# A change to a kernel

A Trainium2 kernel in Tile for eight cores. Each change is traced through the code before it is run; then its result is given, and at the end why.

## The inputs

From the reference program:

~~~python
D_MODEL = 2048
BATCH = 1
SEQ = 256
DEPTH = 2
N_A_LAYERS = DEPTH // 2
N_B_LAYERS = DEPTH - N_A_LAYERS
BLK = 128
ROPE_THETA = 500000.0
NORM_EPS = 1e-6
A_HEAD_DIM = 128
A_HEADS = D_MODEL // A_HEAD_DIM
A_ROT_DIM = A_HEAD_DIM // 4
A_GROUPS = ((128, 1), (512, 4), (2048, 16))
N_A_GROUPS = len(A_GROUPS)
A_GROUP_WIDTH = A_HEADS * A_HEAD_DIM
B_HEADS = D_MODEL // 128
B_NOPE_DIM = 128
B_ROPE_DIM = 64
B_V_DIM = 128
B_Q_LORA = 512
B_KV_LORA = 512
FFN_HIDDEN = -(-(8 * D_MODEL) // (3 * 256)) * 256
kernel_name = 'yoco_dilated_mla_hybrid'
_drawn_inputs = setup_float32
def setup_float32(seed: int = 0) -> dict:
    key = jax.random.key(0)
    ks = jax.random.split(key, 16)
    def w(k, shape, fan_in):
        return jax.random.normal(k, shape, jnp.float32) * fan_in ** -0.5
    def gain(k, shape):
        return 1.0 + 0.02 * jax.random.normal(k, shape, jnp.float32)
    a_cols = N_A_GROUPS * 3 * A_GROUP_WIDTH
    return {
        'x': jax.random.normal(ks[0], (BATCH, SEQ, D_MODEL), jnp.float32),
        'attn_norm_g': gain(ks[1], (DEPTH, D_MODEL)),
        'ffn_norm_g': gain(ks[2], (DEPTH, D_MODEL)),
        'a_w_qkv': w(ks[3], (N_A_LAYERS, D_MODEL, a_cols), D_MODEL),
        'a_w_o': w(ks[4], (N_A_LAYERS, A_GROUP_WIDTH, D_MODEL), A_GROUP_WIDTH),
        'kv_norm_g': gain(ks[5], (D_MODEL,)),
        'b_w_kv_a': w(ks[6], (D_MODEL, B_KV_LORA + B_ROPE_DIM), D_MODEL),
        'b_kv_a_norm_g': gain(ks[7], (B_KV_LORA,)),
        'b_w_kv_b': w(ks[8], (B_KV_LORA, B_HEADS * (B_NOPE_DIM + B_V_DIM)), B_KV_LORA),
        'b_w_q_a': w(ks[9], (N_B_LAYERS, D_MODEL, B_Q_LORA), D_MODEL),
        'b_q_a_norm_g': gain(ks[10], (N_B_LAYERS, B_Q_LORA)),
        'b_w_q_b': w(ks[11], (N_B_LAYERS, B_Q_LORA, B_HEADS * (B_NOPE_DIM + B_ROPE_DIM)), B_Q_LORA),
        'b_w_o': w(ks[12], (N_B_LAYERS, B_HEADS * B_V_DIM, D_MODEL), B_HEADS * B_V_DIM),
        'ffn_w_gu': w(ks[13], (DEPTH, D_MODEL, 2 * FFN_HIDDEN), D_MODEL),
        'ffn_w_down': w(ks[14], (DEPTH, FFN_HIDDEN, D_MODEL), FFN_HIDDEN),
        'final_norm_g': gain(ks[15], (D_MODEL,)),
    }
def setup_float32(seed=0):
    import zlib
    import numpy as np
    out = dict(_drawn_inputs(seed))
    spreads = {}
    factors = {'attn_norm_g': 6.712,
     'ffn_norm_g': 2.72,
     'kv_norm_g': 8.0,
     'b_kv_a_norm_g': 8.0,
     'b_q_a_norm_g': 8.0,
     'final_norm_g': 2.747}
    for name, (base, spread) in spreads.items():
        noise = np.random.default_rng([zlib.crc32(name.encode()), seed]).standard_normal(out[name].shape)
        drawn = base * np.exp(spread * noise) if base else spread * noise
        out[name] = __import__('jax').numpy.asarray(drawn.astype(out[name].dtype))
    for name, factor in factors.items():
        out[name] = (out[name] * factor).astype(out[name].dtype)
    return out
def setup_inputs():
    return {k: jnp.asarray(v).astype(jnp.bfloat16) for k, v in setup_float32(0).items()}
~~~

## The kernel

This version passes the check below. Parts that the changes do not touch are left out, as marked.

~~~python
import ml_dtypes
import numpy as np
import concourse.bass as bass
from concourse import mybir
ALL = ("core_a", "core_b", "hbm")
DT = mybir.dt
F32, F32R, BF16, FP16, U16 = DT.float32, DT.float32r, DT.bfloat16, DT.float16, DT.uint16
ACTF = mybir.ActivationFunctionType
ALU = mybir.AluOpType
AX = mybir.AxisListType
EPS = 1e-6
D = 2048
HID = 704
NEG = -1e30
# ... lines 15 to 29 left out
def _tables():
# ... lines 31 to 40 left out
    rope = np.concatenate([ropea, ropeb], 1).reshape(2, 128, 192).transpose(1, 0, 2)
    q = np.arange(256)[:, None]
    k = np.arange(256)[None, :]
    ms = [(k <= q) & (q - k <= 128), (k <= q) & ((q - k) % 4 == 0), (k <= q) & ((q - k) % 16 == 0)]
    ms = [np.where(m, 0.0, NEG).astype(np.float32) for m in ms]
# ... lines 46 to 48 left out
    masks = np.concatenate([m0, m1], 1)
    return np.ascontiguousarray(rope), np.ascontiguousarray(masks).astype(ml_dtypes.bfloat16)
def kernel(tc, ins, outs):
    nc = tc.nc
    out = outs[0]
    V, S, G, T = nc.vector, nc.scalar, nc.gpsimd, nc.tensor
    pid = nc.sync.partition_id()
    pidv = nc.vector.partition_id()
    rope_np, mask_np = _tables()
    rope_d = nc.inline_tensor(rope_np, name="rope_c")
    mask_d = nc.inline_tensor(mask_np, name="mask_c")
    x = ins["x"]
    from contextlib import ExitStack
    ET = mybir.EngineType
    with ExitStack() as es:
        cp = es.enter_context(tc.sbuf_pool(name="const", bufs=1))
        pm = es.enter_context(tc.psum_pool(name="pm", bufs=1))
        n_ps = [0]
        def ps(shape, dtype=F32, tag="mm"):
            n_ps[0] += 1
            return pm.tile(shape, dtype, name=f"{tag}{n_ps[0]}", tag=tag, bufs=4)
        def st(shape, dtype, name, **kw):
            return cp.tile(shape, dtype, name=name, **kw)
        def k1(shape, dtype, name):
            return st(shape, dtype, name, tag="k1", bufs=6)
        def k2(shape, dtype, name):
# ... lines 75 to 81 stand in the diff
        def ring(name, uses=1):
            i = free_slots.pop(0)
            slot_of[name], refs[name] = i, uses
            return rp.tile([128, 1536], U16, name=name, offset=i * 3072)
        def used(name):
            refs[name] -= 1
            if refs[name] == 0:
                free_slots.append(slot_of[name])
                pump()
        queue = []
        arr = {}
        dma = [1500.0]
        def pump():
            while queue and queue[0][0]():
                queue.pop(0)[1]()
# ... lines 97 to 101 left out
        clock = [0.0]
# ... lines 103 to 146 left out
        def pe(cols):
            return ("pe", cols * 0.513)
        def w(ns):
            return ("w", ns)
        def rel(tag, n=1):
            live[tag] -= n
        recvP = [st([128, 8 * 258], U16, f"recvP{t}") for t in range(2)]
        recvQ = [st([128, 8 * 258], U16, f"recvQ{t}") for t in range(2)]
        def rview(tile, w_):
            return tile[:, : 8 * w_].rearrange("p (r f) -> p r f", r=8)
        loads = []
        def ld(out_, in_, limit=None, key=None):
            n = 2
            for d in out_.shape:
                n *= d
            dma[0] = max(dma[0], clock[0] + 1500) + n / 330.0
            if key is not None:
                arr[key] = dma[0]
            i = nc.sync.dma_start(out=out_, in_=in_)
            if limit is not None and len(loads) >= limit:
# ... lines 167 to 172 stand in the diff
        identf = st([128, 128], F32, "identf")
        G.memset(identf[:], 0.0)
        G.affine_select(out=identf[:], in_=identf[:], compare_op=ALU.not_equal, fill=1.0, base=0, pattern=[[-1, 128]], channel_multiplier=1)
        identb = st([128, 128], BF16, "identb")
        V.tensor_copy(identb[:], identf[:])
        identh = st([128, 128], FP16, "identh")
        V.tensor_copy(identh[:], identf[:])
        mhalf = st([128, 2], F32, "mhalf")
        V.memset(mhalf[:], -0.5)
        onesb = st([128, 1], BF16, "onesb")
        V.memset(onesb[:], 1.0)
        grow = st([32, 128], BF16, "grow")
        nc.scalar.dma_start(out=grow[0:16, :], in_=ins["attn_norm_g"][0, :].rearrange("(c p) -> c p", p=128))
        xb = [recvQ[t][:, 0:D].bitcast(BF16) for t in range(2)]
        junk = [recvP[t][:, 0:D].bitcast(BF16) for t in range(2)]
        ld(xb[0][:, 0:1024], x[0, 0:128, 0:1024])
        ld(xb[0][:, 1024:2048], x[0, 0:128, 1024:2048])
        gf = st([128, 32], F32, "gf")
        G_FFN, G_KV, G_C, G_A1 = 16, 20, 22, 30
        wq = ins["a_w_qkv"][0].rearrange("(k p) (j c) -> p k j c", p=128, j=9)
        wst, wr = {}, {}
        wst_live = [0]
        def load_qkv(g, k):
            if k % 2 == 0:
                wst[g, k] = wst[g, k + 1] = ring(f"wst{g}_{k // 2}", 2)
                wst_live[0] += 1
            w_ = wst[g, k][:, (k % 2) * 768:(k % 2 + 1) * 768].bitcast(BF16)
            ld(w_.rearrange("p (j c) -> p j c", j=3), wq[:, k, g * 3:g * 3 + 3, bass.ds(pid * 256, 256)], key=("w", g, k))
        for k in range(4):
# ... lines 202 to 220 stand in the diff
        wo_src = [ins[n][0].rearrange("(h p) c -> p h c", p=128) for n in ("a_w_o", "b_w_o")]
        gu_src = [ins["ffn_w_gu"][l].rearrange("(k p) (j c) -> p k j c", p=128, j=2) for l in range(2)]
        def load_wo(l, q):
            n = 6 if q < 2 else 4
            w_ = ring(f"wo{l}{q}", 2)[:, 0:n * 256].bitcast(BF16).rearrange("p (h c) -> p h c", h=n)
            ld(w_, wo_src[l][:, 6 * q:6 * q + n, :], LIM, key=("wo", l, q))
            wo[l].append(w_)
        def load_gu(l, k):
            w_ = ring(f"gu{l}_{k}", 2)[:, 0:2 * HID].bitcast(BF16).rearrange("p (j c) -> p j c", j=2)
            ld(w_, gu_src[l][:, k, :, bass.ds(pid * HID, HID)], LIM, key=("gu", l, k))
            gu[l].append(w_)
# ... lines 232 to 241 stand in the diff
            return dn[l][n * 2 + j // 3][:kk, j % 3, :]
        xr_t = [ring(f"xr{i}") for i in range(6)]
        def xr(c, t):
            v = xr_t[c // 3][:].bitcast(F32R).rearrange("p (a b) -> p a b", a=3)
# ... lines 246 to 262 stand in the diff
            V.tensor_scalar_add(ss[:], ss[:], EPS)
            G.tensor_tensor(out=rstdx[t][:], in0=ss[:], in1=mhalf[:, 0:1], op=ALU.pow)
            V.tensor_scalar_mul(rstdxs[t][:], rstdx[t][:], SCALE_A)
        hT = [[st([128, 2, 128], F32, f"h{l}T{t}") for t in range(2)] for l in range(2)]
        gsel = st([128, 1], F32, "gsel")
# ... lines 268 to 282 stand in the diff
                for b in range(2):
                    T.transpose(p[:, b, :], xo[:, t, b * 128:(b + 1) * 128], identb[:])
                V.tensor_copy(hT[0][t][:], p[:])
                rel("c")
                yield pe(256)
            arr["h0",] = clock[0]
        qT, kT, vA = {}, {}, {}
        for g in range(3):
            kT[g] = k2([128, 2, 256], F32, f"kT{g}")
            for t in range(2):
                qT[g, t] = k1([128, 2, 128], F32, f"qT{g}{t}")
                vA[g, t] = h5([128, 256], FP16, f"vA{g}{t}")
        def rope_apply(src, nh, hd, cosw, sinw, tmpname, dst, eng=None):
            e = eng or V
            h = hd // 2
            t1 = st([128, nh, hd], F32, tmpname + "a", tag=tmpname + "a", bufs=2)
            t2 = st([128, nh, hd], F32, tmpname + "b", tag=tmpname + "b", bufs=2)
            e.tensor_mul(t1[:], src, cosw.unsqueeze(1).to_broadcast([128, nh, hd]))
            e.tensor_mul(t2[:, :, 0:h], src[:, :, h:hd], sinw[:, 0:h].unsqueeze(1).to_broadcast([128, nh, h]))
# ... lines 302 to 312 stand in the diff
                w_ = wst[g, k][:, (k % 2) * 768:(k % 2 + 1) * 768].bitcast(BF16)
                e = (0, 1, 0, 2)[k % 4]
                if e == 2:
                    G.tensor_copy(r, w_)
                elif e == 1:
                    S.activation(out=r, in_=w_, func=ACTF.Copy)
                else:
                    V.tensor_copy(r, w_)
                wr[g, k] = r
                if k % 2 == 1:
                    wst_live[0] -= 1
                used(f"wst{g}_{k // 2}")
        def qkv_mm(g, k, t, pq, pv):
            r = wr[g, k]
            T.matmul(pq[:], lhsT=xr(k, t), rhs=r[:, 0:512], start=k == 0, stop=k == 15)
            T.matmul(pv[:], lhsT=xr(k, t), rhs=r[:, 512:768], start=k == 0, stop=k == 15)
# ... lines 329 to 335 stand in the diff
        def qkv_out(g, t, pq, pv):
            qk = k2([128, 4, 128], F32, f"qk{g}{t}")
            S.activation(out=qk[:, 0:2, :], in_=pq[:, 0:256].rearrange("p (a b) -> p a b", a=2), func=ACTF.Copy, scale=rstdxs[t][:])
            V.tensor_scalar_mul(qk[:, 2:4, :], pq[:, 256:512].rearrange("p (a b) -> p a b", a=2), rstdx[t][:])
            S.activation(out=vA[g, t][:], in_=pv[:], func=ACTF.Copy, scale=rstdx[t][:])
            rel("mm", 2)
            rope_apply(qk[:, :, 0:32], 4, 32, rope[:, t, 0:32], rope[:, t, 32:64], "ropa", qk[:, :, 0:32])
            yield w(2000)
            yield "c", 1
            p = ps([128, 4, 128], F32, "c")
            for j in range(4):
                T.transpose(p[:, j, :], qk[:, j, :], identf[:])
            S.copy(qT[g, t][:], p[:, 0:2, :])
            V.tensor_copy(kT[g][:, :, t * 128:(t + 1) * 128], p[:, 2:4, :])
            rel("c")
            yield pe(1024)
            if t == 0:
                if g == 0:
                    yield "c", 2
                    for h in range(2):
                        scA[h] = ps([128, 512], F32, "c")
                        T.matmul(scA[h][:, 0:384], lhsT=identb[:], rhs=masks[:, 0:384], start=True, stop=False)
# ... lines 358 to 365 left out
        def gather(dst, src, w_):
# ... lines 367 to 369 left out
            cc.remote_dma_broadcast_einops(rview(dst, w_), src, remote_sem=sem, repeat="R p f -> S p R f")
            cc.wait_inc(sem, 16, acquire=[dst[:]])
        def alltoall(dst, src, w_):
# ... lines 373 to 375 left out
            cc.remote_dma_broadcast_einops(rview(dst, w_), src, remote_sem=sem, rearrange="R p S f -> S p R f")
            cc.wait_inc(sem, 16, acquire=[dst[:]])
        XW = 2600
        def softmax(scs, n, name):
            nm = st([128, 2], F32, name + "m", tag="nm", bufs=4)
            for i, (sc, _) in enumerate(scs):
# ... lines 382 to 385 left out
            pr = st([128, 768], FP16, name + "p", tag="prob", bufs=2)
            l = st([128, 2], F32, name + "l", tag="l", bufs=4)
            o = 0
            for i, (sc, wd) in enumerate(scs):
                S.activation(out=pr[:, o:o + wd], in_=sc, func=ACTF.Exp, bias=m, scale=1.0, accum_out=l[:, i:i + 1])
                o += wd
            return pr, l
        def softmax2(pr, l, n, parts, name):
            if parts == 2:
                V.tensor_tensor(out=l[:, 0:1], in0=l[:, 0:1], in1=l[:, 1:2], op=ALU.add)
            rl = st([128, 1], F32, name + "r", tag="rl", bufs=4)
            V.reciprocal(rl[:], l[:, 0:1])
# ... lines 398 to 404 stand in the diff
            pT = st([128, 6, 128], FP16, name, tag="pT", bufs=2)
            if cp_:
                V.tensor_copy(pT[:, :nb, :], pt[:, :nb, :])
            else:
                S.copy(pT[:, :nb, :], pt[:, :nb, :])
            return pT
        def attnA0():
            sm = [softmax([(scA[h][:, 0:384], 384)], 384, f"A0{h}") for h in range(2)]
# ... lines 413 to 436 stand in the diff
                sa, sb = ps([128, 512], F32, "c"), ps([128, 256], F32, "c")
                T.matmul(sa[:], lhsT=identb[:], rhs=masks[:, 512:1024], start=True, stop=False)
                T.matmul(sb[:], lhsT=identb[:], rhs=masks[:, 1024:1280], start=True, stop=False)
                yield pe(768)
                for g in range(3):
                    o = sa[:, g * 256:(g + 1) * 256] if g < 2 else sb[:]
                    T.matmul(o, lhsT=qT[g, 1][:, h, :], rhs=kT[g][:, h, :], start=False, stop=g >= 1)
                    yield pe(1024)
                sm = softmax([(sa[:], 512), (sb[:], 256)], 768, f"A1{h}")
# ... lines 446 to 475 stand in the diff
                    T.matmul(pb, lhsT=wo[l][hd // 6][:, hd % 6, b * 128:(b + 1) * 128], rhs=rv[:, hd // 2, (hd % 2) * 128:(hd % 2 + 1) * 128], start=hd == 0, stop=hd == 15)
# ... lines 477 to 492 stand in the diff
            s = st([128, 1], F32, name + "s", tag="rs_s", bufs=4)
            V.reduce_sum(out=s[:], in_=rv.bitcast(F32).rearrange("p r f -> p (r f)"), axis=AX.X)
            return s
        ISPLIT = ((0, 384), (384, 704))
        def ffn(l, t, src, dst):
            yield "prio", 1
            rv = rview(src, 258)
            s = part_sum(rv[:, :, 256:258], f"f{l}{t}")
            r = st([128, 4], F32, f"fr{l}{t}", tag="fr", bufs=4)
            G.tensor_tensor(out=r[:, 0:1], in0=s[:], in1=mhalf[:, 0:1], op=ALU.pow)
            act = k2([128, HID], FP16, f"act{l}{t}")
            aT = k2([128, 6, 128], FP16, f"aT{l}{t}")
            part = st([128, 8, 256], U16, f"part{l}{t}", tag=f"part{t}", bufs=1)
# ... lines 506 to 518 stand in the diff
                pg, pu = ps([128, 512]), ps([128, 512])
                for k in range(16):
                    lhsT = rv[:, k // 2, (k % 2) * 128:(k % 2 + 1) * 128].bitcast(FP16)
                    yield "ld", ("gu", l, k)
                    w_ = gu[l][k]
                    T.matmul(pg[:, :n], lhsT=lhsT, rhs=w_[:, 0, c0:c1], start=k == 0, stop=k == 15)
                    T.matmul(pu[:, :n], lhsT=lhsT, rhs=w_[:, 1, c0:c1], start=k == 0, stop=k == 15)
                    if i == 1:
                        used(f"gu{l}_{k}")
                    yield pe(2 * n)
                    if i == 0 and k == 3:
                        V.tensor_scalar_mul(r[:, 1:2], r[:, 0:1], 0.5)
                        V.tensor_tensor(out=r[:, 2:3], in0=r[:, 0:1], in1=r[:, 1:2], op=ALU.mult)
                    if i == 1 and k == 6:
                        yield "c", 1
                        transp(0, 3)
                        rel("c")
                        yield pe(384)
                th = k2([128, 384], F32, f"th{l}{t}{i}")
                S.activation(out=th[:, :n], in_=pg[:, :n], func=ACTF.Tanh, scale=r[:, 1:2])
                V.scalar_tensor_tensor(out=th[:, :n], in0=th[:, :n], scalar=1.0, in1=pg[:, :n], op0=ALU.add, op1=ALU.mult)
                V.scalar_tensor_tensor(out=act[:, c0:c1], in0=th[:, :n], scalar=r[:, 2:3], in1=pu[:, :n], op0=ALU.mult, op1=ALU.mult)
                rel("mm", 2)
            def evac(n, p):
                o = part[:, 2 * n:2 * n + 2, :].bitcast(FP16)
                pv_ = p[:].rearrange("p (a b) -> p a b", a=2)
                if n == 3:
                    S.copy(o[:, 0:1, :], pv_[:, 0:1, :])
                    V.tensor_copy(o[:, 1:2, :], pv_[:, 1:2, :])
                elif n % 2 == 0:
                    S.copy(o, pv_)
                else:
                    V.tensor_copy(o, pv_)
                rel("mm")
            def dmm(p, n, j0, j1):
# ... lines 554 to 560 stand in the diff
                    yield pe(512)
            yield "mm", 2
            pn_ = [ps([128, 512]) for _ in range(2)]
# ... lines 564 to 567 left out
            rel("c")
            yield pe(384)
            yield "mm", 1
            p2 = ps([128, 512])
            yield from dmm(p2, 2, 0, 3)
# ... lines 573 to 575 left out
            yield from dmm(p2, 2, 3, 6)
            evac(2, p2)
            yield "mm", 1
            p3 = ps([128, 512])
# ... lines 580 to 587 left out
        def b_latent(t, src):
            rv = rview(src, 256).bitcast(FP16)
            h = k1([128, 2, 128], F32, f"h2T{t}")
            lat["h2", t] = h
# ... lines 592 to 621 stand in the diff
            S.copy(pay[:, :, 128:136].bitcast(FP16), p[:, 320:384].rearrange("p (a b) -> p a b", a=8))
            V.tensor_scalar_add(pay[:, :, 136:138].bitcast(F32), p[:, 256:257].unsqueeze(1).to_broadcast([128, 8, 1]), EPS / 8)
# ... lines 624 to 654 stand in the diff
            V.tensor_tensor(out=rh[:, 2:3], in0=rh[:, 0:1], in1=rh[:, 0:1], op=ALU.mult)
            yield w(XW)
        kTB = st([128, 2, 256], FP16, "kTB")
        kpT = st([64, 256], FP16, "kpT")
        vB, qTB, qpT = {}, {}, {}
        def b_qkv(t):
            rv = rview(recvP[t], 138)
            rh = rstdh[t]
            sc = st([128, 2], F32, f"bsc{t}", tag="bsc", bufs=2)
            V.reduce_sum(out=sc[:], in_=rv[:, :, 136:138].bitcast(F32).rearrange("p (a r) f -> p a (r f)", a=2), axis=AX.X)
            V.tensor_scalar(out=sc[:], in0=sc[:], scalar1=rh[:, 2:3], scalar2=EPS, op0=ALU.mult, op1=ALU.add)
            G.tensor_tensor(out=sc[:], in0=sc[:], in1=mhalf[:], op=ALU.pow)
            V.tensor_tensor(out=sc[:], in0=sc[:], in1=rh[:, 0:2], op=ALU.mult)
            kpf = st([128, 1, 64], F32, f"kpf{t}", tag="kpf", bufs=2)
            G.tensor_copy(kpf[:, 0, :].rearrange("p (a b) -> p a b", a=8), rv[:, :, 128:136].bitcast(FP16))
            kp = st([128, 1, 64], FP16, f"kp{t}", tag="kp", bufs=2)
            rope_apply(kpf[:], 1, 64, rope[:, t, 64:128], rope[:, t, 128:192], "ropk", kp[:], eng=G)
            yield "ld", ("qb",)
            yield "c", 2
            pkv, pq = ps([128, 512], F32, "c"), ps([128, 512], F32, "c")
            for r in range(4):
                T.matmul(pq[:, 0:384], lhsT=rv[:, 4 + r, 0:128].bitcast(FP16), rhs=small["qb"][:, r, :], start=r == 0, stop=r == 3)
# ... lines 677 to 708 left out
            S.copy(kTB[:, :, t * 128:(t + 1) * 128], p[:, 2:4, :])
            S.copy(kpT[:, t * 128:(t + 1) * 128], p[:64, 6, :])
            V.tensor_copy(qTB[t][:], p[:, 0:2, :])
            V.tensor_copy(qpT[t][:], p[:64, 4:6, :])
            rel("c")
            yield pe(256)
            yield w(800)
        def attnB(t):
            so = st([128, 256], U16, f"soB{t}", tag=f"so{t}", bufs=1)
            n = 128 * (t + 1)
            yield "c", 2
            pns, scs, sms = [], [], []
            mk = masks[:, 384:512] if t == 0 else masks[:, 512 + 768:512 + 1024]
            for h in range(2):
                sc = ps([128, 512], F32, "c")
                T.matmul(sc[:, :n], lhsT=identb[:], rhs=mk, start=True, stop=False)
                T.matmul(sc[:, :n], lhsT=qTB[t][:, h, :], rhs=kTB[:, h, :n], start=False, stop=False)
                T.matmul(sc[:, :n], lhsT=qpT[t][:, h, :], rhs=kpT[:, :n], start=False, stop=True)
                yield pe(3 * n)
                sms.append(softmax([(sc[:, :n], n)], n, f"B{t}{h}"))
            rel("c", 2)
# ... lines 730 to 757 stand in the diff
                T.matmul(p[:], lhsT=identh[:], rhs=rv[:, r, :], start=False, stop=r == 7)
            yield pe(2560)
            pay = st([128, 258], U16, f"pay9{t}", tag=f"payh{t}", bufs=1)
            ss = st([128, 1], F32, f"ssf{t}", tag="ssf", bufs=2)
            jk = h5([128, 256], BF16, f"jk{t}")
            S.activation(out=jk[:], in_=p[:], func=ACTF.Square, scale=D ** -0.5, accum_out=ss[:])
            V.tensor_tensor(out=pay[:, 0:256].bitcast(FP16), in0=p[:], in1=gfin[:], op=ALU.mult)
            V.tensor_scalar_add(pay[:, 256:258].bitcast(F32), ss[:], EPS / 8)
            rel("c")
            yield w(900)
            gather(recvP[t], pay[:], 258)
            yield w(XW)
            rv = rview(recvP[t], 258)
            s = part_sum(rv[:, :, 256:258], f"fo{t}")
            r = st([128, 1], F32, f"for{t}", tag="for", bufs=2)
            G.tensor_tensor(out=r[:], in0=s[:], in1=mhalf[:, 0:1], op=ALU.pow)
            ob = st([128, 8, 256], BF16, f"ob{t}", tag=f"part{t}", bufs=1)
            V.tensor_scalar_mul(ob[:, 0:5, :], rv[:, 0:5, 0:256].bitcast(FP16), r[:])
            S.activation(out=ob[:, 5:8, :], in_=rv[:, 5:8, 0:256].bitcast(FP16), func=ACTF.Copy, scale=r[:])
            nc.sync.dma_start(out=out[0, t * 128:(t + 1) * 128, 0:1280], in_=ob[:, 0:5, :].rearrange("p a b -> p (a b)"))
            nc.scalar.dma_start(out=out[0, t * 128:(t + 1) * 128, 1280:2048], in_=ob[:, 5:8, :].rearrange("p a b -> p (a b)"))
        def program(t):
# ... lines 780 to 786 left out
            yield from out_proj(0, t, recvP[t], hT[0][t], hT[1][t], G_FFN, recvQ[t])
# ... lines 788 to 796 left out
        def qkv_stream():
            yield "prio", 1
            yield w(3000)
# ... lines 800 to 817 stand in the diff
                    x_stats(0)
                if k == 12:
# ... lines 820 to 826 stand in the diff
            spawn(late_consts(), 3)
            for g in range(1, 3):
# ... lines 829 to 835 stand in the diff
                yield "mm", 2
                a = ps([128, 512]), ps([128, 256])
                for k in range(16):
                    yield from qkv_step(g, k, 1, a)
                spawn(qkv_out(g, 1, *a), 1)
            for i in range(6):
                used(f"xr{i}")
        small = {}
        def load_small(name, n, src, b):
            small[name] = ring(name, 1 if name.endswith("_") else 2)[:, 0:n].bitcast(BF16).rearrange("p (b c) -> p b c", b=b)
            ld(small[name], src.rearrange("(b p) c -> p b c", p=128), LIM, key=(name,))
        def can_wst(k):
            return lambda: free_slots and (k % 2 == 1 or wst_live[0] < 5)
        def can_w():
            return len(free_slots) > 48 - conv_i[0]
        def qpush(f, *a):
            queue.append((can_w, lambda: f(*a)))
# ... lines 853 to 858 stand in the diff
            qpush(load_wo, 0, q)
        for k in range(16):
            qpush(load_gu, 0, k)
# ... lines 862 to 864 left out
        qpush(load_small, "kva_", 1152, ins["b_w_kv_a"][:, :], 2)
        qpush(load_small, "qa_", 1024, ins["b_w_q_a"][0], 2)
        def prescale():
            small["kva"] = kva = ring("kva", 2)[:, 0:1152].bitcast(FP16).rearrange("p (b c) -> p b c", b=2)
            small["qa"] = qa = ring("qa", 2)[:, 0:1024].bitcast(FP16).rearrange("p (b c) -> p b c", b=2)
            spawn(prescale_run(kva, qa), -1)
        def prescale_run(kva, qa):
# ... lines 872 to 879 stand in the diff
        queue.append((lambda: len(free_slots) >= 2 and ("qa_",) in arr, prescale))
        qpush(load_small, "kvb0", 1024, ins["b_w_kv_b"][0:256, :], 2)
        qpush(load_small, "kvb1", 1024, ins["b_w_kv_b"][256:512, :], 2)
        qpush(load_small, "qb", 1536, ins["b_w_q_b"][0], 4)
# ... lines 884 to 895 left out
~~~

## The check

Each version is built for the chip and then run in the instruction-level simulator with its race detector on. The run must end, and the outputs must be finite and agree with the reference within bounds. A version can fail by a data race, a semaphore race, a deadlock, NaN or inf, wrong values, a read of memory that it has not written, or a refusal by the build. The simulator fills memory that was never written with NaN and refuses most reads of bytes that still belong to an earlier tile. Tile gives a tile its slot at its first write; tiles of one tag take their slots in the order in which the code first writes them, while other ready work may be reordered; a deadlock over slots is found when the kernel is built.

## Change 1, to the kernel above

~~~diff
--- before.py
+++ after.py
@@ -75,7 +75,7 @@
             return st(shape, dtype, name, tag="k2", bufs=6)
         def h5(shape, dtype, name):
             return st(shape, dtype, name, tag="h5", bufs=8)
-        NRING = 40
+        NRING = 41
         rp = es.enter_context(tc.sbuf_pool(name="ring", bufs=1))
         free_slots = list(range(NRING))
         refs, slot_of = {}, {}
@@ -167,6 +167,13 @@
                 tc.add_manual_dep(i.ins, loads[-limit].ins.name, mybir.DependencyInfo(mybir.DependencyClass.Sync, mybir.DependencyReason.DATA), reason="bounded queue")
             loads.append(i)
         es.enter_context(tc.manual_schedule(engines={ET.PE, ET.Activation, ET.DVE, ET.Pool, ET.SP}))
+        wz = st([128, 256], BF16, "wz")
+        V.memset(wz[:], 0.0)
+        def warm_pe(n):
+            p = ps([128, 512], F32, "c")
+            for _ in range(n):
+                T.matmul(p[:, 0:256], lhsT=wz[:, 0:128], rhs=wz[:], start=True, stop=True)
+        warm_pe(12)
         warm = st([128, 1], F32, "warm")
         V.memset(warm[:], 0.0)
         S.activation(out=warm[:], in_=warm[:], func=ACTF.Exp)
@@ -202,19 +209,14 @@
             load_qkv(0, k)
         for c in range(2):
             ld(xb[1][:, c * 1024:(c + 1) * 1024], x[0, 128:256, c * 1024:(c + 1) * 1024])
-        nc.scalar.dma_start(out=grow[16:18, :], in_=ins["ffn_norm_g"][0, :].rearrange("(c p) -> c p", p=128))
-        nc.scalar.dma_start(out=grow[18:20, :], in_=ins["ffn_norm_g"][1, :].rearrange("(c p) -> c p", p=128))
-        nc.scalar.dma_start(out=grow[20:22, :], in_=ins["kv_norm_g"][:].rearrange("(c p) -> c p", p=128))
-        nc.scalar.dma_start(out=grow[22:26, :], in_=ins["b_kv_a_norm_g"][:].rearrange("(c p) -> c p", p=128))
-        nc.scalar.dma_start(out=grow[26:30, :], in_=ins["b_q_a_norm_g"][0, :].rearrange("(c p) -> c p", p=128))
-        nc.sync.dma_start(out=grow[30:32, :], in_=ins["attn_norm_g"][1, bass.ds(pid * 256, 256)].rearrange("(c p) -> c p", p=128))
         for k in range(4, 10):
             load_qkv(0, k)
         rope = st([128, 2, 192], F32, "rope")
-        ld(rope[:], rope_d[:, :, :])
         masks = st([128, 512 + 1024], BF16, "masks")
-        ld(masks[:], mask_d[:, :])
-        LIM = 4
+        def table_loads():
+            ld(rope[:], rope_d[:, :, :], key=("tab",))
+            ld(masks[:], mask_d[:, :])
+        LIM = 3
         wo = [[], []]
         gu = [[], []]
         dn = [[], []]
@@ -232,10 +234,10 @@
         def load_dn(l, n, a):
             src = ins["ffn_w_down"][l]
             w_ = ring(f"dn{l}{n}{a}", 2)[:].bitcast(BF16).rearrange("p (j c) -> p j c", j=3)
-            m = 3 - a
+            m = 3 - 2 * a
             ld(w_[:, 0:m, :], src[a * 384:a * 384 + m * 128, n * 512:(n + 1) * 512].rearrange("(j p) c -> p j c", p=128), LIM)
             if a == 1:
-                ld(w_[:64, 2, :], src[640:704, n * 512:(n + 1) * 512], LIM)
+                ld(w_[:96, 1:3, :], src[512:704, n * 512:(n + 1) * 512].rearrange("(j p) c -> p j c", p=96), LIM)
             arr["dn", l, n, a] = dma[0]
             dn[l].append(w_)
         def dnw(l, j, n, kk):
@@ -246,17 +248,19 @@
             return v[:, c % 3, t * 128:(t + 1) * 128]
         rstdx = [st([128, 1], F32, f"rstdx{t}") for t in range(2)]
         rstdxs = [st([128, 1], F32, f"rstdxs{t}") for t in range(2)]
-        def x_transpose(t):
-            for c4 in range(4):
-                p = ps([128, 4, 128], BF16, "c")
-                for c in range(4):
-                    T.transpose(p[:, c, :], xb[t][:, (c4 * 4 + c) * 128:(c4 * 4 + c + 1) * 128], identb[:])
-                for c in range(4):
-                    cc_ = c4 * 4 + c
-                    if c % 2 == 0:
+        def x_transpose(t, tiles):
+            for i in tiles:
+                n = 3 if i < 5 else 1
+                p = ps([128, 3, 128], BF16, "c")
+                for c in range(n):
+                    T.transpose(p[:, c, :], xb[t][:, (i * 3 + c) * 128:(i * 3 + c + 1) * 128], identb[:])
+                if i % 2 == 0:
+                    o = xr_t[i][:].bitcast(F32R).rearrange("p (a b) -> p a b", a=3)[:, 0:n, t * 128:(t + 1) * 128]
+                    V.tensor_tensor(out=o, in0=p[:, 0:n, :], in1=gf[:, 3 * i:3 * i + n].unsqueeze(2).to_broadcast([128, n, 128]), op=ALU.mult)
+                else:
+                    for c in range(n):
+                        cc_ = i * 3 + c
                         S.activation(out=xr(cc_, t), in_=p[:, c, :], func=ACTF.Copy, scale=gf[:, cc_:cc_ + 1])
-                    else:
-                        V.tensor_scalar_mul(xr(cc_, t), p[:, c, :], gf[:, cc_:cc_ + 1])
         def x_stats(t):
             ss = st([128, 1], F32, f"ssx{t}")
             S.activation(out=junk[t], in_=xb[t], func=ACTF.Square, scale=D ** -0.5, accum_out=ss[:])
@@ -268,15 +272,21 @@
         xo = st([128, 2, 256], BF16, "xo")
         gfin = st([128, 256], BF16, "gfin")
         def late_loads():
+            nc.sync.dma_start(out=grow[16:18, :], in_=ins["ffn_norm_g"][0, :].rearrange("(c p) -> c p", p=128))
+            nc.sync.dma_start(out=grow[18:20, :], in_=ins["ffn_norm_g"][1, :].rearrange("(c p) -> c p", p=128))
+            nc.sync.dma_start(out=grow[20:22, :], in_=ins["kv_norm_g"][:].rearrange("(c p) -> c p", p=128))
+            nc.sync.dma_start(out=grow[22:26, :], in_=ins["b_kv_a_norm_g"][:].rearrange("(c p) -> c p", p=128))
+            nc.sync.dma_start(out=grow[26:30, :], in_=ins["b_q_a_norm_g"][0, :].rearrange("(c p) -> c p", p=128))
+            nc.sync.dma_start(out=grow[30:32, :], in_=ins["attn_norm_g"][1, bass.ds(pid * 256, 256)].rearrange("(c p) -> c p", p=128))
             for t in range(2):
                 ld(xo[:, t, :], x[0, t * 128:(t + 1) * 128, bass.ds(pid * 256, 256)], key=("xo",))
             ld(gfin[:], ins["final_norm_g"][:].partition_broadcast(128))
         def late_consts():
+            yield "ld", ("xo",)
             p = ps([128, 32], BF16, "c")
             T.transpose(p[:], grow[:], identb[0:32, 0:32])
             V.tensor_copy(gf[:, 16:32], p[:, 16:32])
             V.tensor_copy(gsel[:], gf[:, bass.ds(pidv + G_C, 1)])
-            yield "ld", ("xo",)
             for t in range(2):
                 yield "c", 1
                 p = ps([128, 2, 128], BF16, "c")
@@ -302,11 +312,11 @@
             e.tensor_mul(t2[:, :, h:hd], src[:, :, 0:h], sinw[:, h:hd].unsqueeze(1).to_broadcast([128, nh, h]))
             e.tensor_add(dst, t1[:], t2[:])
         conv_i = [0]
-        def convert_to(i):
+        def convert_to(i, force=0):
             while conv_i[0] < min(i, 48):
                 n = conv_i[0]
                 g, k = n // 16, n % 16
-                if not free_slots or (g, k) not in wst:
+                if n >= force and (not free_slots or (g, k) not in wst or arr["w", g, k] > clock[0] + 300):
                     return
                 conv_i[0] += 1
                 r = ring(f"wr{g}_{k}", 2)[:, :].bitcast(F32R)
@@ -329,7 +339,7 @@
             used(f"wr{g}_{k}")
         def qkv_step(g, k, t, ab):
             yield "ld", ("w", g, k)
-            convert_to(g * 16 + k + 1)
+            convert_to(g * 16 + k + 1, g * 16 + k + 1)
             qkv_mm(g, k, t, *ab)
             yield pe(768)
         scA = {}
@@ -398,7 +408,7 @@
             pn = st([128, 768], FP16, name + "n", tag="pn", bufs=2)
             V.tensor_scalar_mul(pn[:, :n], pr[:, :n], rl[:])
             return pn
-        def tpv(pn, nb, name, po, h, vf, cp_):
+        def tpv(pn, nb, name, cp_):
             pt = ps([128, 6, 128], FP16, "c")
             for b in range(nb):
                 T.transpose(pt[:, b, :], pn[:, b * 128:(b + 1) * 128], identh[:])
@@ -413,24 +423,24 @@
             rel("c", 2)
             pn = [softmax2(*sm[h], 384, 1, f"A0{h}") for h in range(2)]
             yield w(2400)
-            yield "c", 3
-            po = ps([128, 2, 128], F32, "c")
+            yield "c", 2
             so = st([128, 256], U16, "soA0", tag="so0", bufs=1)
-            pT = [tpv(pn[h], 3, f"pTA0{h}", po, h, None, h == 0) for h in range(2)]
+            pT = [tpv(pn[h], 3, f"pTA0{h}", h == 0) for h in range(2)]
             yield pe(768)
             rel("c", 2)
-            yield w(700)
+            yield w(400)
+            yield "c", 2
+            po = [ps([128, 128], F32, "c") for _ in range(2)]
             for h in range(2):
                 for b in range(3):
-                    T.matmul(po[:, h, :], lhsT=vA[b, 0][:, h * 128:(h + 1) * 128], rhs=pT[h][:, b, :], start=b == 0, stop=b == 2)
-                (S.copy if h == 0 else V.tensor_copy)(so[:, h * 128:(h + 1) * 128].bitcast(FP16), po[:, h, :])
+                    T.matmul(po[h][:], lhsT=vA[b, 0][:, h * 128:(h + 1) * 128], rhs=pT[h][:, b, :], start=b == 0, stop=b == 2)
+                (S.copy if h == 0 else V.tensor_copy)(so[:, h * 128:(h + 1) * 128].bitcast(FP16), po[h][:])
             yield pe(768)
-            rel("c")
-            yield w(500)
+            rel("c", 2)
+            yield w(300)
             gather(recvP[0], so[:], 256)
             yield w(XW + 2000)
         def attnA1():
-            po = None
             so = st([128, 256], U16, "soA1", tag="so1", bufs=1)
             for h in range(2):
                 yield "c", 2
@@ -446,30 +456,29 @@
                 rel("c", 2)
                 pn = softmax2(*sm, 768, 2, f"A1{h}")
                 yield w(3300)
-                if po is None:
-                    yield "c", 1
-                    po = ps([128, 2, 128], F32, "c")
                 yield "c", 1
-                pT = tpv(pn, 6, f"pTA1{h}", po, h, None, True)
+                pT = tpv(pn, 6, f"pTA1{h}", True)
                 rel("c")
                 yield pe(768)
-                yield w(800)
+                yield w(600)
+                yield "c", 1
+                po = ps([128, 128], F32, "c")
                 for b in range(6):
-                    T.matmul(po[:, h, :], lhsT=vA[b // 2, b % 2][:, h * 128:(h + 1) * 128], rhs=pT[:, b, :], start=b == 0, stop=b == 5)
-                (S.copy if h == 0 else V.tensor_copy)(so[:, h * 128:(h + 1) * 128].bitcast(FP16), po[:, h, :])
+                    T.matmul(po[:], lhsT=vA[b // 2, b % 2][:, h * 128:(h + 1) * 128], rhs=pT[:, b, :], start=b == 0, stop=b == 5)
+                (S.copy if h == 0 else V.tensor_copy)(so[:, h * 128:(h + 1) * 128].bitcast(FP16), po[:])
+                rel("c")
                 yield pe(768)
-            rel("c")
-            yield w(500)
+            yield w(300)
             gather(recvP[1], so[:], 256)
             yield w(XW + 2000)
         def out_proj(l, t, src, hin, hout, gcol, dst):
             rv = rview(src, 256).bitcast(FP16)
-            yield "c", 1
-            p = ps([128, 512], F32, "c")
+            yield "c", 2
+            pp = [ps([128, 256], F32, "c") for _ in range(2)]
             pay = st([128, 258], U16, f"payh{l}{t}", tag=f"payh{t}", bufs=1)
-            sq = st([128, 2, 128], BF16, f"sqh{l}{t}", tag="sq", bufs=2)
+            sq = [st([128, 128], BF16, f"sqh{l}{t}{b}", tag="sq", bufs=4) for b in range(2)]
             for b in range(2):
-                pb = p[:, b * 128:(b + 1) * 128]
+                pb = pp[b][:, 0:128]
                 for hd in range(16):
                     if b == 0 and hd % 6 == 0:
                         yield "ld", ("wo", l, hd // 6)
@@ -477,16 +486,17 @@
                     if hd % 4 == 3:
                         yield pe(512)
                 V.tensor_add(hout[:, b, :], pb, hin[:, b, :])
-                S.activation(out=sq[:, b, :], in_=hout[:, b, :], func=ACTF.Square, scale=D ** -0.5)
+                S.activation(out=sq[b][:], in_=hout[:, b, :], func=ACTF.Square, scale=D ** -0.5)
                 V.tensor_scalar_mul(pay[:, b * 128:(b + 1) * 128].bitcast(FP16), hout[:, b, :], gf[:, gcol + b:gcol + b + 1])
             for q in range(3):
                 used(f"wo{l}{q}")
-            yield w(1000)
+            yield w(300)
+            ms = pp[0][:, 128:129]
             for b in range(2):
-                T.matmul(p[:, 256:257], lhsT=sq[:, b, :], rhs=onesb[:], start=b == 0, stop=b == 1)
-            V.tensor_scalar_add(pay[:, 256:258].bitcast(F32), p[:, 256:257], EPS / 8)
-            rel("c")
-            yield w(400)
+                T.matmul(ms, lhsT=sq[b][:], rhs=onesb[:], start=b == 0, stop=b == 1)
+            V.tensor_scalar_add(pay[:, 256:258].bitcast(F32), ms, EPS / 8)
+            rel("c", 2)
+            yield w(300)
             gather(dst, pay[:], 258)
             yield w(XW)
         def part_sum(rv, name):
@@ -506,13 +516,13 @@
             def transp(j0, j1):
                 pt = ps([128, 3, 128], FP16, "c")
                 for j in range(j0, j1):
-                    n = 128 if j < 5 else 64
-                    T.transpose(pt[:n, j - j0, :], act[:, j * 128:j * 128 + n], identh[:])
+                    c, n = (j * 128, 128) if j < 4 else (512 + (j - 4) * 96, 96)
+                    T.transpose(pt[:n, j - j0, :], act[:, c:c + n], identh[:])
                 if j1 == 6:
-                    S.copy(aT[:, j0:5, :], pt[:, 0:5 - j0, :])
-                    V.tensor_copy(aT[:64, 5, :], pt[:64, 2, :])
+                    S.copy(aT[:, 3, :], pt[:, 0, :])
+                    S.copy(aT[:96, 4:6, :], pt[:96, 1:3, :])
                 else:
-                    S.copy(aT[:, j0:j1, :], pt[:, 0:j1 - j0, :])
+                    S.copy(aT[:, 0:3, :], pt[:, 0:3, :])
             for i, (c0, c1) in enumerate(ISPLIT):
                 n = c1 - c0
                 yield "mm", 2
@@ -554,7 +564,7 @@
                 for j in range(j0, j1):
                     if j % 3 == 0:
                         yield "ld", ("dn", l, n, j // 3)
-                    kk = 128 if j < 5 else 64
+                    kk = 128 if j < 4 else 96
                     T.matmul(p[:], lhsT=aT[:kk, j, :], rhs=dnw(l, j, n, kk), start=j == 0, stop=j == 5)
                     if j % 3 == 2:
                         used(f"dn{l}{n}{j // 3}")
@@ -592,30 +602,31 @@
             yield "ld", ("pre",)
             kva, qa = small["kva"], small["qa"]
             h16 = h5([128, 2, 128], FP16, f"h16{t}")
-            sq = st([128, 2, 128], BF16, f"sqb{t}", tag="sq", bufs=2)
-            yield "c", 1
-            p = ps([128, 512], F32, "c")
+            sq = [st([128, 128], BF16, f"sqb{t}{b}", tag="sq", bufs=4) for b in range(2)]
+            yield "c", 2
+            pp = [ps([128, 128], F32, "c") for _ in range(2)]
             for b in range(2):
-                pb = p[:, b * 128:(b + 1) * 128]
+                pb = pp[b][:]
                 for r in range(8):
                     T.matmul(pb, lhsT=rv[:, r, b * 128:(b + 1) * 128], rhs=identh[:], start=r == 0, stop=r == 7)
                 yield pe(1024)
                 V.tensor_add(h16[:, b, :], pb, hT[1][t][:, b, :])
-                V.tensor_add(h[:, b, :], pb, hT[1][t][:, b, :])
-                S.activation(out=sq[:, b, :], in_=h[:, b, :], func=ACTF.Square, scale=D ** -0.5)
-            yield "c", 2
-            p1, p2 = ps([128, 512], F32, "c"), ps([128, 512], F32, "c")
-            yield w(450)
+            for b in range(2):
+                V.tensor_add(h[:, b, :], pp[b][:], hT[1][t][:, b, :])
+                S.activation(out=sq[b][:], in_=h[:, b, :], func=ACTF.Square, scale=D ** -0.5)
+            rel("c", 2)
+            yield w(400)
+            yield "c", 3
+            p1, p2, p = ps([128, 512], F32, "c"), ps([128, 512], F32, "c"), ps([128, 512], F32, "c")
             for b in range(2):
                 T.matmul(p1[:], lhsT=h16[:, b, :], rhs=kva[:, b, 0:512], start=b == 0, stop=b == 1)
-                yield pe(512)
             for b in range(2):
                 T.matmul(p2[:], lhsT=h16[:, b, :], rhs=qa[:, b, :], start=b == 0, stop=b == 1)
-                yield pe(512)
             for b in range(2):
                 T.matmul(p[:, 320:384], lhsT=h16[:, b, :], rhs=kva[:, b, 512:576], start=b == 0, stop=b == 1)
             for b in range(2):
-                T.matmul(p[:, 256:257], lhsT=sq[:, b, :], rhs=onesb[:], start=b == 0, stop=b == 1)
+                T.matmul(p[:, 256:257], lhsT=sq[b][:], rhs=onesb[:], start=b == 0, stop=b == 1)
+            yield pe(2200)
             pay = st([128, 8, 138], U16, f"pay4{t}", tag=f"pay4{t}", bufs=1)
             S.copy(pay[:, 0:4, 0:128].bitcast(FP16), p1[:].rearrange("p (a b) -> p a b", a=4))
             V.tensor_copy(pay[:, 4:8, 0:128].bitcast(FP16), p2[:].rearrange("p (a b) -> p a b", a=4))
@@ -624,31 +635,30 @@
             rel("c", 3)
             used("kva")
             used("qa")
-            yield w(1000)
+            yield w(700)
             alltoall(recvQ[t], pay[:], 138)
             yield w(XW)
         def b_sum(t):
             rv = rview(recvQ[t], 138)
-            yield "c", 1
-            p = ps([128, 512], F32, "c")
+            yield "c", 2
+            p, p2 = ps([128, 128], F32, "c"), ps([128, 64], F32, "c")
             for r in range(8):
-                T.matmul(p[:, 0:128], lhsT=rv[:, r, 0:128].bitcast(FP16), rhs=identh[:], start=r == 0, stop=r == 7)
+                T.matmul(p[:], lhsT=rv[:, r, 0:128].bitcast(FP16), rhs=identh[:], start=r == 0, stop=r == 7)
             pay = st([128, 138], U16, f"pay5{t}", tag=f"pay5{t}", bufs=1)
             sq = st([128, 128], BF16, f"sqc{t}", tag="sqc", bufs=2)
-            S.activation(out=sq[:], in_=p[:, 0:128], func=ACTF.Square, scale=512.0 ** -0.5)
+            S.activation(out=sq[:], in_=p[:], func=ACTF.Square, scale=512.0 ** -0.5)
             s = part_sum(rv[:, :, 136:138], f"bs{t}")
             rh = rstdh[t]
             G.tensor_tensor(out=rh[:, 0:1], in0=s[:], in1=mhalf[:, 0:1], op=ALU.pow)
-            V.tensor_scalar_mul(pay[:, 0:128].bitcast(FP16), p[:, 0:128], gsel[:])
-            yield pe(1024)
+            V.tensor_scalar_mul(pay[:, 0:128].bitcast(FP16), p[:], gsel[:])
             for r in range(8):
-                T.matmul(p[:, 128:136], lhsT=identh[:], rhs=rv[:, r, 128:136].bitcast(FP16), start=r == 0, stop=r == 7)
-            V.tensor_scalar_mul(pay[:, 128:136].bitcast(FP16), p[:, 128:136], rh[:, 0:1])
-            yield pe(400)
-            yield w(300)
-            T.matmul(p[:, 256:257], lhsT=sq[:], rhs=onesb[:], start=True, stop=True)
-            V.tensor_copy(pay[:, 136:138].bitcast(F32), p[:, 256:257])
-            rel("c")
+                T.matmul(p2[:, 0:8], lhsT=identh[:], rhs=rv[:, r, 128:136].bitcast(FP16), start=r == 0, stop=r == 7)
+            yield pe(1300)
+            yield w(200)
+            T.matmul(p2[:, 16:17], lhsT=sq[:], rhs=onesb[:], start=True, stop=True)
+            V.tensor_copy(pay[:, 136:138].bitcast(F32), p2[:, 16:17])
+            V.tensor_scalar_mul(pay[:, 128:136].bitcast(FP16), p2[:, 0:8], rh[:, 0:1])
+            rel("c", 2)
             yield w(400)
             gather(recvP[t], pay[:], 138)
             V.tensor_scalar_mul(rh[:, 1:2], rh[:, 0:1], SCALE_B)
@@ -730,28 +740,33 @@
             pns = [softmax2(*sms[h], n, 1, f"B{t}{h}") for h in range(2)]
             yield w(1700)
             yield "c", 2
-            po = ps([128, 2, 128], F32, "c")
-            pt = ps([128, 4, 128], FP16, "c")
             pT = st([128, 6, 128], FP16, f"pTB{t}", tag="pT", bufs=2)
             for h in range(2):
+                pt = ps([128, 2, 128], FP16, "c")
                 for b in range(t + 1):
-                    T.transpose(pt[:, h * 2 + b, :], pns[h][:, b * 128:(b + 1) * 128], identh[:])
-                (V.tensor_copy if h == 0 else S.copy)(pT[:, h * 2:h * 2 + t + 1, :], pt[:, h * 2:h * 2 + t + 1, :])
-            yield pe(256 * (t + 1))
-            yield w(500)
-            for h in range(2):
-                for b in range(t + 1):
-                    T.matmul(po[:, h, :], lhsT=vB[b][:, h, :], rhs=pT[:, h * 2 + b, :], start=b == 0, stop=b == t)
-                (S.copy if h == 0 else V.tensor_copy)(so[:, h * 128:(h + 1) * 128].bitcast(FP16), po[:, h, :])
+                    T.transpose(pt[:, b, :], pns[h][:, b * 128:(b + 1) * 128], identh[:])
+                (V.tensor_copy if h == 0 else S.copy)(pT[:, h * 2:h * 2 + t + 1, :], pt[:, 0:t + 1, :])
             yield pe(256 * (t + 1))
             rel("c", 2)
-            yield w(400)
+            yield w(300)
+            yield "c", 2
+            for h in range(2):
+                po = ps([128, 128], F32, "c")
+                for b in range(t + 1):
+                    T.matmul(po[:], lhsT=vB[b][:, h, :], rhs=pT[:, h * 2 + b, :], start=b == 0, stop=b == t)
+                (S.copy if h == 0 else V.tensor_copy)(so[:, h * 128:(h + 1) * 128].bitcast(FP16), po[:])
+            yield pe(256 * (t + 1))
+            rel("c", 2)
+            yield w(300)
             gather(recvQ[t], so[:], 256)
             yield w(XW)
         def final(t):
             yield "c", 1
             rv = rview(recvQ[t], 256).bitcast(FP16)
             p = ps([128, 256], F32, "c")
+            if t == 1:
+                for _ in range(10):
+                    T.matmul(p[:, 0:256], lhsT=wz[:, 0:128], rhs=wz[:], start=True, stop=True)
             for b in range(2):
                 T.matmul(p[:, b * 128:(b + 1) * 128], lhsT=lat["h3", t][:, b, :], rhs=identf[:], start=b == 0, stop=False)
             for r in range(8):
@@ -800,18 +815,22 @@
             p = ps([128, 16], BF16, "c")
             T.transpose(p[:], grow[0:16, :], identb[0:16, 0:16])
             V.tensor_copy(gf[:, 0:16], p[:])
-            x_transpose(0)
-            yield w(1500)
+            x_transpose(0, (0, 1))
+            convert_to(2, 2)
+            x_transpose(0, (2, 3))
+            convert_to(4, 4)
+            x_transpose(0, (4, 5))
+            yield w(1800)
             yield "mm", 2
             a = ps([128, 512]), ps([128, 256])
             for k in range(4):
                 yield from qkv_step(0, k, 0, a)
-            x_transpose(1)
+            x_transpose(1, range(6))
             yield pe(2048)
             yield "mm", 2
             b = ps([128, 512]), ps([128, 256])
             for k in range(4, 16):
-                convert_to(k + 3)
+                convert_to(k + 6)
                 yield from qkv_step(0, k, 0, a)
                 yield from qkv_step(0, k - 4, 1, b)
                 if k == 8:
@@ -820,7 +839,7 @@
                     x_stats(1)
             spawn(qkv_out(0, 0, *a), 0)
             for k in range(12, 16):
-                convert_to(k + 6)
+                convert_to(k + 8)
                 yield from qkv_step(0, k, 1, b)
             spawn(qkv_out(0, 1, *b), 1)
             ccs[0] = es.enter_context(tc.collective(replica_groups=[list(range(8))], shared_outs=[r[:] for r in recvP + recvQ], sems=18))
@@ -829,7 +848,7 @@
                 yield "mm", 2
                 a = ps([128, 512]), ps([128, 256])
                 for k in range(16):
-                    convert_to(g * 16 + k + 4)
+                    convert_to(g * 16 + k + 7)
                     yield from qkv_step(g, k, 0, a)
                 spawn(qkv_out(g, 0, *a), 0)
             for g in range(1, 3):
@@ -853,6 +872,8 @@
         for g in range(3):
             for k in range(0 if g else 10, 16):
                 queue.append((can_wst(k), lambda g=g, k=k: load_qkv(g, k)))
+            if g == 0:
+                queue.append((lambda: True, table_loads))
             if g == 1:
                 queue.append((lambda: True, late_loads))
         for q in range(3):
@@ -872,8 +893,10 @@
             yield "prio", -1
             yield "ld", ("qa_",)
             for b in range(2):
-                G.tensor_scalar(out=kva[:, b, :], in0=small["kva_"][:, b, :], scalar1=gf[:, G_KV + b:G_KV + b + 1], scalar2=None, op0=ALU.mult)
-                G.tensor_scalar(out=qa[:, b, :], in0=small["qa_"][:, b, :], scalar1=gf[:, G_A1 + b:G_A1 + b + 1], scalar2=None, op0=ALU.mult)
+                V.tensor_scalar_mul(kva[:, b, :], small["kva_"][:, b, :], gf[:, G_KV + b:G_KV + b + 1])
+                yield w(1000)
+                V.tensor_scalar_mul(qa[:, b, :], small["qa_"][:, b, :], gf[:, G_A1 + b:G_A1 + b + 1])
+                yield w(1000)
             used("kva_")
             used("qa_")
             arr["pre",] = clock[0]
~~~

### Trace

1. Hunks in order.
 - `NRING = 41`: one more 3072-byte ring slot.
 - `wz` (512 bytes) and `warm_pe(12)`: an unread tile of PSUM tag "c".
 - Early `grow` and table loads move into `late_loads` and `table_loads`; `LIM` goes 4 to 3.
 - `load_dn`, `transp` and `dmm`: the FFN's last 192 rows split 96+96.
 - `x_transpose(t, tiles)`: three chunks per bank, one V op on even tiles.
 - `late_consts`: the wait moves to the front.
 - `convert_to(i, force)`: an arrival test and a forced mode.
 - `tpv`, `attnA0`, `attnA1`, `out_proj`, `b_latent`, `b_sum`, `attnB`: PSUM tiles split; tag "sq" becomes 4 buffers of 256 bytes.
 - `final`: ten dummy matmuls for `t == 1`.
 - `qkv_stream`: new conversion distances. The queue gains `table_loads`. Prescale moves from G to V.

2. Space. Growth is 3072 + 512 = 3584 bytes; "sq" stays at 1024 (2×512 against 4×256). The ring is 41×3072 = 125952. Adding the printed tiles: recv 16512, masks and rope 4608, identities and `wz` 1536, k1 6144, k2 12288, h5 4096, hT 4096, xo and gfin 1536, rope temporaries 3072, part 8192, payloads about 7000, prob/pn/pT 9216, kTB and kpT 1536, small ones about 4000. That is near 209800 bytes. The Trainium skill's SBUF page gives about 208 KiB usable, 212992 bytes. `vB`, `qTB` and `qpT` are allocated in lines left out, so the exact total cannot be formed. The printed part fits, and a residual risk stays.

3. `warm_pe`: `wz` is memset in full before the twelve matmuls read it. Operands are BF16, 256 columns, inside one bank. Nothing reads the tile, so its last accessor is the twelfth matmul and the slot is freed by earlier PE work. Closed.

4. Are `rope` and `masks` loaded before they are read? The key `("tab",)` is not waited on in any printed line. The queue holds g=0, k=10..15, then `(lambda: True, table_loads)`. Initially `wst_live` is 5 (k=0..9). Converting k=1 frees a pair and loads 10/11; k=3 loads 12/13; k=5 loads 14/15. `pump` then continues at once into `table_loads`. `qkv_out(0, 0)` is spawned after `qkv_step(0, 15, ...)`, which waits for `("w", 0, 15)`. The load of k=15 is therefore already emitted, and the tables follow it in the same `pump`. Closed by the `while queue and queue[0][0]()` loop.

5. `grow[16:32]`: its only reader is the 32-row transpose in `late_consts`, now behind `yield "ld", ("xo",)`. `late_loads` emits the six grow DMAs before the `xo` loads that set this key, so writers precede the reader in code. Rows 0:16 come from the Activation queue, as before. `gf[:, 16:32]` and `gsel` are used by `out_proj`, prescale and `b_sum`. Prescale needs `qa_`, which is queued behind wo, gu and more, far more slots than are free before g=1 and g=2 run their t=1 pass. `late_consts` can run once `xo` arrives, and `xo` is queued right behind the g=1 weights. Each 196 KB weight load costs about 596 in `ld`'s clock against 394 for `pe(768)`, so the stream pauses on loads.

6. That first `p` in `late_consts` is not reserved by `yield "c"`. Could it be a fifth live "c" tile? During g=1, `scA` holds two. `qkv_out` takes one, reads it and releases it between two yields. So three are live at most, and the four buffers suffice. It would fail only if `late_consts` were delayed into the attention phases; the scheduler's lines are left out. Nothing printed forces that.

7. `convert_to` forced. Could `wst[g, k]` or a slot be missing? `qkv_step` first waits for `("w", g, k)`, so the tile exists; `convert_to(2, 2)` and `(4, 4)` touch k=0..3, loaded up front. Slots at g=2, n=38: xr 6, wr 22, wst 5, total 33. At n=47: xr 6, wr 31, one wst, plus the new one, total 39 of 41. Later loads keep `len(free_slots) > 48 - conv_i[0]`. Could `arr["w", g, k+1]` be absent while `wst` has it? Only when the even load took the last slot; then `not free_slots` returns first, and the next `used` pumps the odd load. Closed.

8. Can delayed conversion starve the loads? The forced call converts k at its own step, and each odd k frees a pair. The five live pairs always include the one in use, so the next load is issued. Closed.

9. `x_transpose`: i=0..4 carry chunks 0..14, i=5 carries chunk 15, matching `xr_t[c // 3]`. Bank use is 3×128×2 = 768 bytes. The V op has one PSUM input, an SBUF broadcast of `gf[:, 3i:3i+n]` and an SBUF output, so the rule of one PSUM tensor input holds. `gf[:, 0:16]` is written just before. Each tile is read before the next yield. Forced copies in between wait only on earlier DMAs.

10. FFN. a=0 loads rows 0..383. For a=1, m=1 loads 384..511, then 512..703 as (2, 96) into `w_[:96, 1:3]`. `transp` takes j=4 from column 512 and j=5 from 608, ending at 704. `aT[:96, 4:6]` is written from `pt[:96, 1:3]`, and `dmm` reads 96 rows for j=4,5. Contraction rows agree and no unwritten partitions 96..127 are read.

11. `out_proj`: `ms` lies in `pp[0]`, column 128, and its first matmul clears only flags, not data. `pp[0][:, 0:128]` is finished by then, and Tile orders its V read against the PE write in that bank. "sq" has four buffers, two per call; two token programs give four at most.

12. `b_latent`: both `pp` tiles are read before the release; then three "c" tiles are requested with none held, which removes a hold-and-wait. The groups at 320:384 and 256:257 run one after the other. `b_sum`: the group in `p2[:, 0:8]` is complete before column 16 starts; its data survives the flag clear, and V reads it afterwards. `rh[:, 0:1]` is written by G earlier in code.

13. Reuse of the receive buffers: in `b_sum`, every read of `recvQ` feeds `pay` or `rh`, and `rh` feeds `pay`, before the gather. The sends still follow the reads by data.

14. `attnA0`, `attnA1`, `attnB`: each head has its own bank; reservations of 2, 1 and 2 match the tiles made. At t=1 of `attnB`, `pt[:, 0:2]` fills `pT[:, h*2:h*2+2]`, which the matmuls then read; at t=0 indices 0 and 2 are both written and read.

15. `final(1)`: the dummies set flags over 256 columns. The b=0 matmul has start=True, and the Trainium skill's PSUM page says this clears the whole bank's flags on the written quadrants. The b=1 matmul with start=False therefore overwrites the zeros. The sums are unchanged.

16. Prescale on V: bf16 SBUF in, FP16 SBUF out, a per-partition fp32 scalar. `arr["pre",]` is set after all four ops, and `used("kva_")` follows the reads. `LIM = 3` only waits on earlier DMAs.

17. Weighing. The riskiest new access is the unguarded read of `rope` and `masks`, closed by `table_loads` following the k=15 load in one `pump`. Residual doubts are the unformed space total and the unreserved "c" tile. No printed line leads to a failure, so a pass is forecast.

Verdict before the run: it passes the check (chance of passing: 79 in 100).

### Result

The version passed the check.

## Why change 1 passed

A near version produced NaN or inf:

~~~text
concourse.bass_interp.WorkerFailure: Worker process crashed during simulation: 1 (exit code 1), 2 (exit code 1), 3 (exit code 1), 4 (exit code 1), 5 (exit code 1), 6 (exit code 1), 7 (exit code 1), 8 (exit code 1)
Worker 1 raised bass_rust.NonfiniteError: c19_444 has 2048 nan elements, 100%
(The other workers' errors are in this exception's `raised`, and on stderr.)
~~~

From that version to this one:

~~~diff
--- before.py
+++ after.py
@@ -283,9 +283,9 @@
             ld(gfin[:], ins["final_norm_g"][:].partition_broadcast(128))
         def late_consts():
+            yield "ld", ("xo",)
             p = ps([128, 32], BF16, "c")
             T.transpose(p[:], grow[:], identb[0:32, 0:32])
             V.tensor_copy(gf[:, 16:32], p[:, 16:32])
             V.tensor_copy(gsel[:], gf[:, bass.ds(pidv + G_C, 1)])
-            yield "ld", ("xo",)
             for t in range(2):
                 yield "c", 1
~~~

The change could most easily break where the `grow` loads moved into `late_loads`, which `pump` emits only once the queue reaches it behind the g=1 weights. `late_consts` is spawned before the g=1 pass, and its `T.transpose(p[:], grow[:], identb[0:32, 0:32])` reads all 32 rows. The line that keeps it right is `yield "ld", ("xo",)` at the head of the generator. That key is set by `ld(xo...)`, emitted after the six `grow` DMAs in the same call. So when the generator resumes, the writers of rows 16 to 31 stand earlier in the code, and Tile orders the read behind them.

The near version differs only in having that yield after the transpose and the `gsel` copy. There the transpose could be written before the `grow[16:32]` DMAs. Tile then sees no earlier writer, and the read meets the simulator's NaN fill. The message fits: `c19_444 has 2048 nan elements, 100%`. The name is that of a tag "c" tile, and the printed `ps` calls give number 19 to the first PSUM tile made after `b` in `qkv_stream`. In `late_consts`, `V.tensor_copy(gf[:, 16:32], p[:, 16:32])` reads 128 × 16 = 2048 elements, exactly the columns that the transpose filled from the 16 unloaded rows, so all of them are NaN. The message names no instruction, but its count and its 100% both match that read of the transpose's output. The rule comes from the code and the check: Tile orders a read only behind writes already traced.

On a chip. No chip run of this version is shown, and a pass in the simulator leaves that open.

The trace in hindsight. The forecast was right. Step 5 decided it: "writers precede the reader in code", through the wait on `("xo",)`, which is exactly what the near version lacks. Step 17 ranked the `rope` and `masks` read as riskiest instead. The sum of step 7 at n=47 stands: 6 + 31 + 1 is 38 before the new slot and 39 with it, and the 31 already include g=1's sixteen, which are held until its t=1 pass. The later loads come on top of that sum, under the reserve that the step states next. The result settles the space doubt of step 2 and the unreserved "c" tile of step 6 for this build; both rested on left-out lines.

To carry over. When loads move into a function that a queue emits later, check that those loads are emitted before every reader's first read, for example by a wait in the reader's generator on a key set after them, since Tile orders a read only behind writes already in the code.
